# A change to a kernel

A Trainium2 kernel in Tile for eight cores. Each change is traced through the code before it is run; then its result is given, and at the end why.

## The inputs

From the reference program:

~~~python
D_MODEL = 1024
BATCH = 1
SEQ = 512
DEPTH = 2
GRID_W = 64
CTX_LEN = 256
MIX_W = D_MODEL
N_MIXERS = 4
GROUP_W = MIX_W // N_MIXERS
HEAD_DIM = 64
A_HEADS = GROUP_W // HEAD_DIM
A_KV_HEADS = A_HEADS // 2
A_WINDOW = 128
A_BLOCK = 128
B_CHUNK = 128
B_GROUPS = 4
B_GROUP_W = GROUP_W // B_GROUPS
C_POOLS = (2, 4, 8, 16)
C_GROUP_W = GROUP_W // len(C_POOLS)
D_HEADS = GROUP_W // HEAD_DIM
D_WIN_ROWS = 8
D_WIN_COLS = 16
FF_DIM = ((8 * D_MODEL + 3 * 256 - 1) // (3 * 256)) * 256
ROPE_BASE = 10000.0
NORM_EPS = 1e-6
NEG_INF = -1e30
IN_WIDTHS = (A_HEADS * HEAD_DIM, A_KV_HEADS * HEAD_DIM, A_KV_HEADS * HEAD_DIM,
             GROUP_W, GROUP_W,
             GROUP_W,
             D_HEADS * HEAD_DIM, D_HEADS * HEAD_DIM, D_HEADS * HEAD_DIM)
IN_TOTAL = sum(IN_WIDTHS)
kernel_name = "hymba_style_hybrid_dit_block"
_drawn_inputs = setup_float32
def setup_float32(seed: int = 0) -> dict:
    key = jax.random.key(0)
    ks = jax.random.split(key, 24)
    f32 = jnp.float32
    def nrm(k, shape, s):
        return jax.random.normal(k, shape, f32) * s
    D, L = D_MODEL, DEPTH
    return {
        "x": nrm(ks[0], (BATCH, SEQ, D), 1.0),
        "c": nrm(ks[1], (BATCH, D), 1.0),
        "ctx": nrm(ks[2], (BATCH, CTX_LEN, D), 1.0),
        "c_ctx": nrm(ks[3], (D,), 1.0),
        "w_mod": nrm(ks[4], (L, D, 6 * D), 0.5 * D ** -0.5),
        "b_mod": nrm(ks[5], (L, 6 * D), 0.02),
        "g_mix": 1.0 + nrm(ks[6], (L, D), 0.05),
        "g_ffn": 1.0 + nrm(ks[7], (L, D), 0.05),
        "w_in": nrm(ks[8], (L, D, IN_TOTAL), D ** -0.5),
        "w_out": nrm(ks[9], (L, MIX_W, D), MIX_W ** -0.5),
        "a_q_gain": 1.0 + nrm(ks[10], (L, HEAD_DIM), 0.05),
        "a_k_gain": 1.0 + nrm(ks[11], (L, HEAD_DIM), 0.05),
        "a_sink": nrm(ks[12], (L, A_HEADS), 0.5),
        "b_v_gain": 1.0 + nrm(ks[13], (L, GROUP_W), 0.05),
        "b_w_s": nrm(ks[14], (L, B_GROUPS, B_CHUNK, B_CHUNK), B_CHUNK ** -0.5),
        "b_b_s": 1.0 + nrm(ks[15], (L, B_GROUPS, B_CHUNK), 0.02),
        "c_w_pool": nrm(ks[16], (L, len(C_POOLS), C_GROUP_W, C_GROUP_W), C_GROUP_W ** -0.5),
        "c_scale": 1.0 + nrm(ks[17], (L, GROUP_W), 0.1),
        "d_q_gain": 1.0 + nrm(ks[18], (L, HEAD_DIM), 0.05),
        "d_k_gain": 1.0 + nrm(ks[19], (L, HEAD_DIM), 0.05),
        "d_rpb": nrm(ks[20], (L, D_HEADS, 2 * D_WIN_ROWS - 1, 2 * D_WIN_COLS - 1), 0.1),
        "w_gate": nrm(ks[21], (L, D, FF_DIM), D ** -0.5),
        "w_up": nrm(ks[22], (L, D, FF_DIM), D ** -0.5),
        "w_down": nrm(ks[23], (L, FF_DIM, D), FF_DIM ** -0.5),
    }
def setup_float32(seed=0):
    import zlib
    import numpy as np
    out = dict(_drawn_inputs(seed))
    spreads = {}
    factors = {'ctx': 2.943,
     'g_mix': 3.296,
     'g_ffn': 2.693,
     'a_q_gain': 8.0,
     'a_k_gain': 8.0,
     'a_sink': 8.0,
     'b_v_gain': 7.296,
     'b_b_s': 8.0,
     'c_scale': 3.061,
     'd_q_gain': 8.0,
     'd_k_gain': 8.0,
     'd_rpb': 39.765}
    for name, (base, spread) in spreads.items():
        noise = np.random.default_rng([zlib.crc32(name.encode()), seed]).standard_normal(out[name].shape)
        drawn = base * np.exp(spread * noise) if base else spread * noise
        out[name] = __import__('jax').numpy.asarray(drawn.astype(out[name].dtype))
    for name, factor in factors.items():
        out[name] = (out[name] * factor).astype(out[name].dtype)
    return out
def setup_inputs():
    return {k: jnp.asarray(v).astype(jnp.bfloat16) for k, v in setup_float32(0).items()}
~~~

## The kernel

This version passes the check below. Parts that the changes do not touch are left out, as marked.

~~~python
import numpy as np
import concourse.bass as bass
from concourse import mybir
BF = mybir.dt.bfloat16
F32 = mybir.dt.float32
AF = mybir.ActivationFunctionType
OP = mybir.AluOpType
AXL = mybir.AxisListType
AX = ("core_a", "core_b", "hbm")
GRP = [list(range(8))]
NEG = -1e30
def input_shard_spec():
# ... lines 13 to 25 left out
def _tables():
# ... lines 27 to 63 left out
    t["msk"] = _bf(np.concatenate([mul[:, fl], add[:, fl]], axis=2))
# ... lines 65 to 76 left out
    pc = np.zeros((8, 128, 8), np.float32)
    for r in range(8):
        if r < 4:
            pc[r, :, r] = 1.0
            pc[r, :, 5] = 1.0
        else:
            pc[r, :, 4] = NEG
            pc[r, :, 6] = 1.0
    t["pc"] = pc
    return t
def kernel(tc, ins, outs):
    nc = tc.nc
    T = {k: nc.inline_tensor(v, name="tab_" + k) for k, v in _tables().items()}
    from contextlib import ExitStack
    with ExitStack() as es:
        W = es.enter_context(tc.sbuf_pool(name="W", bufs=1))
        A = es.enter_context(tc.sbuf_pool(name="A", bufs=1))
# ... lines 94 to 96 left out
        PC = es.enter_context(tc.psum_pool(name="PC", bufs=2))
        dram = es.enter_context(tc.tile_pool(name="dram", bufs=1, space=bass.MemoryType.DRAM))
        def big():
            return PB.tile([128, 1024], F32, name="S")
        def sp(dt=F32):
            return PP.tile([128, 512 if dt == F32 else 1024], dt, name="pt")
        def sc(dt=F32):
            return PC.tile([128, 512 if dt == F32 else 1024], dt, name="bc")
        def exch(pairs, mode, stream=None, after=()):
            with ExitStack() as st:
                for t in after:
                    st.enter_context(tc.issue_after(t.ins))
# ... lines 109 to 115 left out
        gate = [None]
        def ld(out, in_, eng=None):
            d = (eng or nc.sync).dma_start(out=out, in_=in_)
            if gate[0] is not None:
                tc.add_manual_dep(d.ins, gate[0].ins.name, SYNC, reason="bulk load behind the exchange")
            return d
        pidS = nc.sync.partition_id()
        pidT = nc.tensor.partition_id()
        pidG = nc.gpsimd.partition_id()
        typ = pidS // 4
        c2 = W.tile([128, 2], BF, name="c2")
        nc.sync.dma_start(out=c2[:, 0:1], in_=ins["c"].rearrange("o d -> d o"))
        nc.scalar.dma_start(out=c2[:, 1:2], in_=ins["c_ctx"][:].rearrange("(d o) -> d o", o=1))
        wm0 = W.tile([128, 6144], BF, name="wm0", tag="wm")
        nc.sync.dma_start(out=wm0[:, 0:2048], in_=ins["w_mod"][0, :, 0:2048])
        cst = W.tile([128, 896], BF, name="cst")
        nc.scalar.dma_start(out=cst[:], in_=T["cst"][:, :])
# ... lines 133 to 135 left out
        nc.scalar.dma_start(out=xsh[0:64, :], in_=ins["x"][0])
        nc.scalar.dma_start(out=xsh[64:96, :], in_=ins["ctx"][0])
        vecr = W.tile([128, 128], BF, name="vecr")
        cs2 = W.tile([128, 2, 512], F32, name="cs2")
        cosT, sinT = cs2[:, 0, :], cs2[:, 1, :]
        pct = W.tile([128, 8], F32, name="pct")
        band = W.tile([128, 4, 96], BF, name="band")
        msk = W.tile([128, 2, 896], BF, name="msk")
        mulT, addT = msk[:, 0, :], msk[:, 1, :]
        vec2r = W.tile([16, 128], BF, name="vec2r")
        wqkv = [W.tile([128, 8, 192], BF, name=f"wqkv{l}") for l in range(2)]
        wbc = {}
# ... lines 148 to 156 left out
        rT = [W.tile([128, 896], BF, name=f"rT{l}") for l in range(2)]
        skr = W.tile([128, 2, 4], BF, name="skr")
        qoff = pidS * 64 + typ * 1024
        koff = typ * (pidS * 64 + 1280) + (1 - typ) * ((pidS // 2) * 64 + 256)
        voff = typ * (pidS * 64 + 1536) + (1 - typ) * ((pidS // 2) * 64 + 384)
        qoff, koff, voff = [nc.sync.snap(nc.s_assert_within(v, 0, 1984)) for v in (qoff, koff, voff)]
        def load_qkv(l):
            wi = ins["w_in"][l].rearrange("(k p) f -> p k f", p=128)
            ld(wqkv[l][:, :, 0:64], wi[:, :, bass.ds(qoff, 64)])
            ld(wqkv[l][:, :, 64:128], wi[:, :, bass.ds(koff, 64)])
# ... lines 167 to 173 stand in the diff
            nc.vector.memset(rp[:], 0.0)
            nc.gpsimd.dma_start(out=rp[:, :, 48:79], in_=ins["d_rpb"][:, bass.ds(pidG % 4, 1)].rearrange("l h a b -> (h a) l b"))
            nc.gpsimd.dma_start(out=scr[:].rearrange("(l a b) -> a l b", l=2, a=16)[0:15], in_=rp[:])
        def load_rT(l, eng):
            for r2 in range(2):
                o = l * 2048 + (1 - r2) * 128
                src = scr[o:o + 1]
                src = bass.AP(tensor=src.tensor, offset=src.offset, ap=[[1, 64], [128, 14], [1, 64]])
                ld(rT[l][r2 * 64:(r2 + 1) * 64, :].rearrange("p (m c) -> p m c", c=64), src, eng)
        def load_small(l):
            ws = ins["b_w_s"][l]
            ld(wsr[l][0:64], ws[:, bass.ds((pidS % 2) * 64, 64), :].rearrange("g p q -> p g q"))
            ld(wsr[l][64:96], ws[:, bass.ds((pidS % 4) * 32, 32), :].rearrange("g p q -> p g q"))
            ld(bsr[l][:, 0:64], ins["b_b_s"][l][:, bass.ds((pidS % 2) * 64, 64)])
            ld(bsr[l][:, 64:96], ins["b_b_s"][l][:, bass.ds((pidS % 4) * 32, 32)])
            nc.gpsimd.memset(wpool[l][:], 0.0)
            for g2 in range(2):
                ld(wpool[l][g2 * 64:(g2 + 1) * 64, :, g2 * 64:(g2 + 1) * 64],
                   ins["c_w_pool"][l].rearrange("(a b) c d -> b c a d", b=2)[g2])
        def load_out(l):
            wo[l] = W.tile([128, 8, 1024], BF, name=f"wo{l}", tag="wo")
            w = ins["w_out"][l]
            ld(wo[l][:, 4:8, :], w[256:768, :].rearrange("(k p) n -> p k n", p=128))
            for half, base in ((0, 0), (1, 768)):
                v = w[base:base + 256, :].rearrange("(R j p) n -> j R p n", R=4, j=4)
                for j in range(4):
                    ld(wo[l][half * 64:(half + 1) * 64, j, :], v[j])
        def load_gu(l):
            ld(wg[l][:], ins["w_gate"][l].rearrange("(k p) f -> p k f", p=128))
            ld(wu[l][:], ins["w_up"][l].rearrange("(k p) f -> p k f", p=128))
# ... lines 204 to 224 stand in the diff
        nc.vector.memset(one1[:], 1.0)
        epst = W.tile([128, 1], F32, name="epst")
        nc.vector.memset(epst[:], 1e-6)
        act = nc.scalar.activation
        V = nc.vector
        mm = nc.tensor.matmul
        def lnexp():
            return nc.scalar.preload_act_table_set("natural_log_exp_and_others")
        HS = [slice(0, 4), slice(4, 8)]
        last = [None]
# ... lines 235 to 238 left out
        def modulation(l, wm, s0, s1):
            return mod_send(l, mod_mm(wm, s0, s1), s0, s1)
        def mod_mm(wm, s0, s1):
            n = (s1 - s0) * 8
            ps = sc()
# ... lines 244 to 247 left out
        def mod_send(l, ps, s0, s1):
# ... lines 249 to 252 left out
            return mg, send([(mg[:], mp[:], "R p f -> S p R f")], "repeat", stream="m")
        def mod_finish(l, mg, s0, s1):
            n = (s1 - s0) * 8
            md = mod[l][:, s0:s1].rearrange("p s k v -> p (s k v)")
            V.tensor_reduce(md, mg[:].rearrange("p r f -> p f r"), AXL.X, OP.add)
            mv = mod[l][:, s0:s1].rearrange("p s k v -> p (s k) v")
            b = vec[:, l * 48 + s0 * 8:l * 48 + s1 * 8].unsqueeze(2).to_broadcast([128, n, 2])
            V.tensor_add(mv, mv, b)
            for s, gb in ((1, 96), (4, 112)):
                if s0 <= s < s1:
                    v = mod[l][:, s]
                    g = vec[:, gb + l * 8:gb + l * 8 + 8].unsqueeze(2).to_broadcast([128, 8, 2])
                    V.scalar_tensor_tensor(v, v, 1.0, g, OP.add, OP.mult)
        def bc(l, s, v, n, h):
            return mod[l][:, s, 4 * h:4 * h + 4, v].unsqueeze(2).to_broadcast([128, 4, n])
        class Norm:
# ... lines 269 to 281 left out
            def sums(self):
                ps = sc() if self.n == 64 else sp()
                for k in range(8):
                    mm(ps[:, 0:self.n], ones, self.sq[:, k, :], start=k == 0, stop=k == 7)
                act(self.r[:], ps[:, 0:self.n], AF.Ln, bias=epst[:])
                act(self.r[:], self.r[:], AF.Exp, scale=-0.5)
# ... lines 288 to 292 left out
            def fin(self):
                n, v = self.n, self.v
                H = [A.tile([128, 4, 16 + 8 * n], BF, name=f"H{self.tag}{h}") for h in range(2)]
                prs = []
                for h, ks in enumerate(HS):
                    in1 = bc(self.l, self.s_sc, v, n, h) if self.early else self.rb()
                    V.tensor_tensor(self.a[:, ks], self.a[:, ks], in1, OP.mult)
                    V.tensor_tensor(self.hT[:, ks], self.a[:, ks], bc(self.l, self.s_sh, v, n, h), OP.add)
                    if self.pads:
                        nc.gpsimd.memset(H[h][:, :, 0:8], 0.0)
                        nc.gpsimd.memset(H[h][:, :, 8 + 8 * n:16 + 8 * n], 0.0)
                    prs.append((H[h][:, :, 8:8 + 8 * n], self.hT[:, ks, :], "R p k t -> S p k (R t)"))
                tr = send(prs, "repeat", stream="c" if v else None)
                return self.hT, H, tr
        vec2 = W.tile([128, 16], F32, name="vec2")
        def prep_gain(l, d):
            gq = W.tile([128, 1], F32, name=f"gq{l}")
            g2 = W.tile([128, 1], F32, name=f"g2{l}")
            V.tensor_mul(gq[:], vec2[:, 10 + l:11 + l], pct[:, 5:6])
            V.tensor_mul(g2[:], vec2[:, 12 + l:13 + l], pct[:, 6:7])
# ... lines 313 to 317 left out
        def prep_bias(l, d):
            skf = W.tile([128, 1], F32, name=f"skf{l}")
            sk = W.tile([128, 1], BF, name=f"sk{l}")
            t4 = W.tile([128, 4], F32, name=f"t4{l}")
            V.tensor_tensor(t4[:], skr[:, l, :], pct[:, 0:4], OP.mult)
            V.tensor_reduce(skf[:], t4[:], AXL.X, OP.add)
            V.tensor_add(sk[:], skf[:], pct[:, 4:5])
            TT = W.tile([128, 896], BF, name=f"TT{l}")
            V.tensor_tensor(TT[:], rT[l][:], mulT, OP.mult)
            V.tensor_tensor(TT[:], TT[:], addT, OP.add)
            d.update(TT=TT, sk=sk)
        def prep_bc(l, d):
            wsT = W.tile([128, 4, 96], BF, name=f"wsT{l}")
            tp = sc(BF)
            for g in range(4):
                nc.tensor.transpose(tp[:, g * 96:(g + 1) * 96], wsr[l][:, g, :], ident[0:96, 0:96])
            V.tensor_copy(wsT[:].rearrange("p g t -> p (g t)"), tp[:, 0:384])
            bsb = W.tile([128, 2, 96], F32, name=f"bsb{l}")
            ps = sc()
            for gp in range(2):
                mm(ps[:, gp * 96:(gp + 1) * 96], sel[:, gp, :], bsr[l][:], start=True, stop=True)
            V.tensor_copy(bsb[:].rearrange("p g t -> p (g t)"), ps[:, 0:192])
            d.update(wsT=wsT, bsb=bsb)
        class QK:
            def __init__(self, l, H, n, pr, tag):
                self.l, self.H, self.n, self.pr = l, H, n, pr
                self.ss = {}
                Tn = 8 * n
                self.ps = [big(), big()] if n == 64 else [sp()]
                self.sq = A.tile([128, Tn], BF, name=f"qsq{n}")
                self.sd = A.tile([128, Tn], F32, name=f"qsd{n}")
                self.q = A.tile([64, Tn], BF, name=f"qT{tag}")
                self.k = A.tile([64, Tn], BF, name=f"kT{tag}")
                if n == 64:
                    self.qn = A.tile([128, Tn], BF, name="qn")
                    self.t1 = A.tile([128, Tn], F32, name="t1")
            def p(self, i):
                return self.ps[i][:, 0:256]
            def proj(self, i):
                for k in range(8):
                    mm(self.p(i), wqkv[self.l][:, k, 0:128], self.H[k // 4][:, k % 4, 8 + 256 * i:264 + 256 * i], start=k == 0, stop=k == 7)
            def square(self, i):
                c = slice(256 * i, 256 * i + 256)
                act(self.sq[:, c], self.p(i), AF.Square)
                if self.n == 64:
                    nc.scalar.copy(self.qn[:, c], self.p(i))
                    V.scalar_tensor_tensor(self.t1[:, c], self.p(i), self.pr["gq"][:], cosT[:, c], OP.mult, OP.mult)
            def sums(self, i):
                c = slice(256 * i, 256 * i + 256)
                ss = self.ss[i] = sp() if self.n == 64 else self.ps[i]
                mm(ss[:, 256:512], oblk, self.sq[:, c], start=True, stop=True)
                if self.n == 64:
                    mm(ss[:, 0:256], self.pr["rg"][:], self.qn[:, c], start=True, stop=True)
                act(self.sd[:, c], ss[:, 256:512], AF.Ln, bias=epst[:])
                act(self.sd[:, c], self.sd[:, c], AF.Exp, scale=-0.5)
            def rope(self, i):
                c = slice(256 * i, 256 * i + 256)
                t2 = A2.tile([128, 256], F32, name="t2")
                V.tensor_tensor(t2[:], self.ss[i][:, 0:256], sinT[:, c], OP.mult)
                V.tensor_tensor(self.t1[:, c], self.t1[:, c], t2[:], OP.add)
            def fin(self, i):
                c = slice(256 * i, 256 * i + 256)
                if self.n == 64:
                    V.tensor_tensor(self.k[:, c], self.t1[64:128, c], self.sd[64:128, c], OP.mult)
                    V.tensor_tensor(self.q[:, c], self.t1[0:64, c], self.sd[0:64, c], OP.mult)
                else:
# ... lines 384 to 398 stand in the diff
                self.pr, self.q, self.kts, self.vts, self.TT, self.asrc, self.n = pr, q, kts, vts, TT, asrc, n
                self.nk = sum(w for _, w in kts)
                self.rbo = 896 if n == 64 else 384
                self.S_, self.st, self.P, self.pt, self.PT, self.D, self.rb = {}, {}, {}, {}, {}, {}, {}
            def S(self, i, js=None):
                if i not in self.S_:
                    self.S_[i] = big() if self.n == 64 else sc()
                S = self.S_[i]
                o = 0
                for j, (kT, w) in enumerate(self.kts):
                    if js is None or j in js:
                        hasb = self.TT is not None and j == 0
                        if hasb:
                            b0 = 384 - 128 * i
                            mm(S[:, o:o + w], flip, self.TT[:, b0:b0 + w], start=True, stop=False)
                        mm(S[:, o:o + w], self.q[:, i * 128:(i + 1) * 128], kT[:, 0:w], start=not hasb, stop=True)
                    o += w
                if js is None or len(self.kts) - 1 in js:
                    mm(S[:, o:o + 1], ident, self.pr["sk"][:], start=True, stop=True)
            def sm(self, i):
                S, nk = self.S_[i], self.nk
                st = self.st[i] = A2.tile([128, 4], F32, name="st")
                V.tensor_reduce(st[:, 0:1], S[:, 0:nk + 1], AXL.X, OP.max, negate=True)
                P = self.P[i] = A2.tile([128, nk + 1], BF, name=f"P{self.n}")
                act(P[:], S[:, 0:nk + 1], AF.Exp, bias=st[:, 0:1], accum_out=st[:, 1:2])
            def T(self, i):
                nk = self.nk
                nkt = nk // 128
                st, S = self.st[i], self.S_[i]
# ... lines 428 to 430 left out
                pt = sp(BF)
# ... lines 432 to 436 left out
                mm(S[0:64, self.rbo:self.rbo + 128], one1[:], D[:], start=True, stop=True)
# ... lines 438 to 440 left out
                nc.scalar.copy(rb[:], S[0:64, self.rbo:self.rbo + 128])
                nc.scalar.copy(PT[:, hk:nkt], pv[:, hk:nkt])
            def pv(self, i):
                nd = 128 // self.n
                ps = sp()
                for kt, (v, vi) in enumerate(self.vts):
                    mm(ps[0:64, 0:128], v[:, vi, :], self.PT[i][:, kt, :], start=kt == 0, stop=kt == len(self.vts) - 1)
                V.tensor_tensor(self.asrc[:, i * nd:(i + 1) * nd, :], ps[0:64, 0:128].rearrange("p (s t) -> p s t", s=nd),
                                self.rb[i][:].rearrange("p (s t) -> p s t", s=nd), OP.mult)
            def send(self, tag):
                att = A.tile([128, 4, self.n], BF, name=f"att{tag}", tag=f"att{self.n}")
                tr = send([(att[:], self.asrc[:], "R (j p) S t -> S (R p) j t")], "rearrange", stream="c" if self.n == 32 else None)
                return att, tr
        class Mix:
            def __init__(self, l, pr, streams):
                self.l, self.pr, self.streams = l, pr, streams
# ... lines 457 to 460 left out
                self.vps = sc()
                self.ups = sc()
                self.cps, self.cins = {}, {}
            def uv(self, j):
                l = self.l
                hT, H, n = self.streams[j]
                o = self.offs[j]
                dv = 2 if n == 64 else 4
                for k in range(8):
                    mm(self.vps[:, j * 256:j * 256 + 256], H[k // 4][:, k % 4, bass.ds((pidT // dv) * 128 + 8, 128)],
                       wbc[l][:, k, 256:512], start=k == 0, stop=k == 7)
                for m in range(2):
                    for k in range(8):
                        mm(self.ups[:, m * 96 + o:m * 96 + o + n], wbc[l][:, k, m * 128:(m + 1) * 128], hT[:, k, :], start=k == 0, stop=k == 7)
            def gelu(self):
                ns, Wd = len(self.streams), self.Wd
                act(self.gv[:, 0:ns], self.vps[:].rearrange("p (a b) -> p a b", a=2)[:, 0:ns], AF.Gelu_apprx_tanh)
                act(self.u[:, :, 0:Wd], self.ups[:, 0:192].rearrange("p (m t) -> p m t", m=2)[:, :, 0:Wd], AF.Gelu_apprx_tanh)
                lnexp()
            def c(self, j):
                hT, H, n = self.streams[j]
                w = n + 16
                cps = sc()
                for k in range(8):
                    mm(cps[0:w, 0:256], H[k // 4][:, k % 4, bass.ds(pidT * n, w)], wbc[self.l][:, k, 512:768], start=k == 0, stop=k == 7)
                self.cps[j] = cps
# ... lines 487 to 493 stand in the diff
                for j in range(len(self.streams)):
                    bs = A.tile([128, 6], F32, name=f"bst{j}")
                    V.bn_stats(bs[:], self.gv[:, j])
                    mv = A.tile([128, 4], F32, name=f"bmv{j}")
                    V.bn_aggr(mv[:, 0:2], bs[:])
                    act(mv[:, 2:3], mv[:, 1:2], AF.Ln, bias=epst[:])
                    act(mv[:, 3:4], mv[:, 2:3], AF.Exp, scale=-0.5)
                    mvs.append(mv)
                self.mvs = mvs
            def vhat(self):
                for j, mv in enumerate(self.mvs):
                    vh = A.tile([128, 256], BF, name=f"vh{j}")
                    V.tensor_scalar(vh[:], self.gv[:, j], mv[:, 0:1], mv[:, 3:4], OP.subtract, OP.mult)
                    self.vh.append(vh)
            def pool(self):
                l, Wd = self.l, self.Wd
                pps = sc()
                for j, ((hT, H, n), o) in enumerate(zip(self.streams, self.offs)):
                    cin = self.cins[j]
                    for g in range(4):
                        mm(pps[(g % 2) * 64:(g % 2) * 64 + 64, (g // 2) * 96 + o:(g // 2) * 96 + o + n],
                           cin[:, g * 64:(g + 1) * 64], band[0:n + 16, g, o:o + n], start=True, stop=True)
# ... lines 516 to 518 left out
            def z(self):
                l, Wd = self.l, self.Wd
                zps = sc()
                zv = zps[:, 0:192].rearrange("p (m t) -> p m t", m=2)
                for (hT, H, n), o, vh in zip(self.streams, self.offs, self.vh):
                    for g in range(4):
                        mm(zv[(g % 2) * 64:(g % 2) * 64 + 64, g // 2, o:o + n], vh[:, g * 64:(g + 1) * 64],
                           self.pr["wsT"][:, g, o:o + n], start=True, stop=True)
                ops_ = sc()
# ... lines 528 to 533 left out
                for gp in range(2):
                    V.scalar_tensor_tensor(zt[:, gp, 0:Wd], zv[:, gp, 0:Wd], vec2[:, 6 + 2 * l + gp:7 + 2 * l + gp],
                                           self.pr["bsb"][:, gp, 0:Wd], OP.mult, OP.add)
                V.tensor_tensor(mb[:, 0:2, 0:Wd], zt[:, :, 0:Wd], self.u[:, :, 0:Wd], OP.mult)
        class Out:
            def __init__(self, l, mb, o, xt, n, tag):
# ... lines 540 to 542 left out
                self.ps = [(big() if n == 64 else sc())[:, 0:4 * n].rearrange("p (d t) -> p d t", d=4) for _ in range(2)]
# ... lines 544 to 555 left out
                ks = HS[h]
                V.tensor_tensor(self.x1[:, ks], self.ps[h], bc(self.l, 2, self.v, self.n, h), OP.mult)
                V.tensor_tensor(self.x1[:, ks], self.x1[:, ks], self.xt[:, ks], OP.add)
        class FFN:
            def __init__(self, l, H, n, xt, chunks=None):
                self.l, self.H, self.n, self.xt = l, H, n, xt
                self.v = 0 if n == 64 else 1
                self.Tn = 8 * n
                self.av = A.tile([128, 3, self.Tn], BF, name=f"act{n}")
                self.x2 = A.tile([128, 8, n], F32, name="x2x" if n == 64 else "x2c")
                self.chunks = chunks or [[0, 1, 2, 3], [4, 5, 6, 7]]
# ... lines 567 to 578 stand in the diff
                    mm(self.ps[f][0:M, o:o + self.Tn], wt[:, k, f * 128:f * 128 + M], self.H[k // 4][:, k % 4, 8:8 + self.Tn], start=k == 0, stop=k == 7)
            def silu(self, f):
                M = 128 if f < 2 else 96
                ps, Tn = self.ps[f], self.Tn
                if self.n == 64:
                    s = A2.tile([128, Tn], BF, name="sg")
                    act(s[0:M], ps[0:M, 0:Tn], AF.Silu)
                    V.tensor_tensor(self.av[0:M, f, :], ps[0:M, Tn:2 * Tn], s[0:M], OP.mult)
                    return
                t = self.t[f] = A2.tile([128, Tn], F32, name="sgc")
                V.tensor_scalar(t[0:M], ps[0:M, 0:Tn], -1.0, 43.0, OP.mult, OP.min)
                act(t[0:M], t[0:M], AF.Exp)
                act(t[0:M], t[0:M], AF.Ln, bias=1.0)
                act(t[0:M], t[0:M], AF.Exp, scale=-1.0)
            def gate(self, f):
                M = 128 if f < 2 else 96
                ps, Tn, t = self.ps[f], self.Tn, self.t[f]
                V.tensor_tensor(t[0:M], ps[0:M, 0:Tn], t[0:M], OP.mult)
                V.tensor_tensor(self.av[0:M, f, :], ps[0:M, Tn:2 * Tn], t[0:M], OP.mult)
            def down(self, c, d):
                ch = self.chunks[c]
                if d == 0:
                    self.src = A.tile([128, 8, len(ch), self.n], BF, name=f"ds{self.n}{c}", tag=f"ds{self.n}{c}" if c < 2 else "ds320")
                dt = ch[d]
                ps = sp() if self.n == 64 or d % 2 else sc()
# ... lines 604 to 610 stand in the diff
                return send([(dst[:], self.src[:], "R p S d t -> S p R d t")], "rearrange",
                            stream="c" if self.n == 32 else (None, "b", "d")[c])
            def reduce(self, c):
                ch = self.chunks[c]
                n, x2, dc = self.n, self.x2, len(ch)
                ps = big()
                for r in range(8):
                    mm(ps[:, 0:dc * n], ident, self.dst[c][:, r].rearrange("p d t -> p (d t)"), start=r == 0, stop=r == 7)
                for o in range(0, dc, 4):
                    ks = slice(ch[o], ch[o] + min(4, dc))
                    m = ks.stop - ks.start
# ... lines 622 to 628 stand in the diff
        act(cs[:], c2[:], AF.Silu)
        lnexp()
        mg, trm = modulation(0, wm0, 0, 2)
        load_rT(0, nc.gpsimd)
        xT = A.tile([128, 8, 64], F32, name="xT0")
        xTc = A.tile([128, 8, 32], F32, name="xT0c")
        tp = sc(BF)
        for k in range(8):
            nc.tensor.transpose(tp[:, k * 96:(k + 1) * 96], xsh[:, k * 128:(k + 1) * 128], ident[0:96, 0:96])
        tv = tp[:, 0:768].rearrange("p (k t) -> p k t", k=8)
        V.tensor_copy(xT[:], tv[:, :, 0:64])
# ... lines 640 to 645 left out
            ncx.half(h)
        nx.sums()
        ncx.sums()
        tp = sc(BF)
        nc.tensor.transpose(tp[:, 0:128], vecr[:], ident)
        vec = W.tile([128, 128], F32, name="vec")
        V.tensor_copy(vec[:], tp[:, 0:128])
        nx.pre()
        ncx.pre()
        mod_finish(0, mg, 0, 2)
# ... lines 656 to 665 stand in the diff
        ld(band[:].rearrange("p a b -> p (a b)"), T["band"][bass.ds(pidS, 1)].rearrange("o p g f -> (o p) (g f)"))
        load_out(0)
        load_gu(0)
        load_rT(1, nc.sync)
        tp = sc(BF)
        nc.tensor.transpose(tp[:, 0:16], vec2r[:], ident[0:16, 0:16])
        V.tensor_copy(vec2[:], tp[:, 0:16])
        prs = [dict(), dict()]
# ... lines 674 to 694 stand in the diff
            at.T(0)
            at.T(1)
            f[1]()
            at.S(2)
            at.sm(2)
            at.pv(0)
            at.S(3)
            at.sm(3)
            at.pv(1)
            f[2]()
            at.T(2)
            at.T(3)
            f[3]()
# ... lines 708 to 743 stand in the diff
            ld(wm1[:, h * 2048:(h + 1) * 2048], ins["w_mod"][1, :, h * 2048:(h + 1) * 2048])
        gate[0] = tra
        load_dn(0)
        mx.pool()
        mx.z()
        atc.S(0)
        atc.S(1)
        ox = Out(0, mx.mb, 0, xT, 64, "x0")
        ox.mbpart()
        mod_finish(0, later[0], 2, 6)
        atc.sm(0)
        atc.sm(1)
        atc.T(0)
        atc.T(1)
# ... lines 758 to 765 left out
        nx.sums()
        mps = mod_mm(wm1, 0, 6)
        _, H2x, trx = nx.fin()
        mg1, _ = mod_send(1, mps, 0, 6)
        oc = Out(0, mx.mb, 64, xTc, 32, "c0")
        oc.mbpart()
        ncx = Norm(0, oc.x1, 32, 3, 4, "c")
        for h in range(2):
            oc.attpart(attc, h)
            ncx.half(h)
        ncx.sums()
        _, H2c, trc = ncx.fin()
        gate[0] = trc
        load_qkv(1)
        load_uv(1)
# ... lines 781 to 806 stand in the diff
        fx.reduce(0)
        nx.half(0)
        for d in range(4, 8):
            fc.down(0, d)
        fc.a2a(0)
# ... lines 812 to 817 stand in the diff
        load_out(1)
        load_gu(1)
        fc.reduce(0)
        ncx = Norm(1, fc.x2, 32, 0, 1, "c")
        ncx.half(0)
        ncx.half(1)
# ... lines 824 to 849 stand in the diff
        mx.pool()
        mx.z()
        ox = Out(1, mx.mb, 0, fx.x2, 64, "x1")
        ox.mbpart()
        nx = Norm(1, ox.x1, 64, 3, 4, "x")
        for h in range(2):
            ox.attpart(att, h)
            nx.half(h)
# ... lines 858 to 864 stand in the diff
            w = len(ch)
            xb = A2.tile([128, w, 64], BF, name="xb")
            V.tensor_copy(xb[:], fx.x2[:, ch[0]:ch[0] + w])
            tp = sc(BF)
            for k in range(w):
                nc.tensor.transpose(tp[0:64, k * 128:(k + 1) * 128], xb[:, k, :], ident)
            osrc = A2.tile([64, 128 * w], BF, name="osrc")
            V.tensor_copy(osrc[:], tp[0:64, 0:128 * w])
            og = W.tile([64, 8, 128 * w], BF, name=f"og{c}", tag=("wm", "wbc", "wo")[c])
            send([(og[:], osrc[:], "R p f -> S p R f")], "repeat", stream=("o", "p", "q")[c])
            nc.sync.dma_start(out=outs[0][0].rearrange("(r t) d -> t r d", r=8)[:, :, ch[0] * 128:(ch[0] + w) * 128], in_=og[:])
~~~

## The check

Each version is built for the chip and then run in the instruction-level simulator with its race detector on. The run must end, and the outputs must be finite and agree with the reference within bounds. A version can fail by a data race, a semaphore race, a deadlock, NaN or inf, wrong values, a read of memory that it has not written, or a refusal by the build. The simulator fills memory that was never written with NaN and refuses most reads of bytes that still belong to an earlier tile. Tile gives a tile its slot at its first write; tiles of one tag take their slots in the order in which the code first writes them, while other ready work may be reordered; a deadlock over slots is found when the kernel is built.

## Change 1, to the kernel above

~~~diff
--- before.py
+++ after.py
@@ -167,7 +167,8 @@
             ld(wqkv[l][:, :, 128:192], wi[:, :, bass.ds(voff, 64)])
         def load_uv(l):
             wbc[l] = W.tile([128, 8, 768], BF, name=f"wbc{l}", tag="wbc")
-            ld(wbc[l][:, :, 0:512], ins["w_in"][l].rearrange("(k p) f -> p k f", p=128)[:, :, 512:1024])
+            for h in (1, 0):
+                ld(wbc[l][:, :, 256 * h:256 * h + 256], ins["w_in"][l].rearrange("(k p) f -> p k f", p=128)[:, :, 512 + 256 * h:768 + 256 * h])
         def load_c(l):
             ld(wbc[l][:, :, 512:768], ins["w_in"][l].rearrange("(k p) f -> p k f", p=128)[:, :, 1024:1280])
         def load_rpb():
@@ -204,21 +205,12 @@
         def load_dn(l):
             ld(wd[l][:, 0:2, :], ins["w_down"][l][0:256].rearrange("(k p) f -> p k f", p=128))
             ld(wd[l][0:96, 2, :], ins["w_down"][l][256:352])
+        nc.vector.memset(vec2r[:], 0.0)
         load_rpb()
         ld(cs2[:].rearrange("p a b -> p (a b)"), T["cs"][bass.ds(typ, 1)].rearrange("o p f -> (o p) f"))
         ld(vecr[0:96, :], ins["b_mod"].rearrange("l (k p) -> (l k) p", p=128))
         ld(vecr[96:112, :], ins["g_mix"].rearrange("l (k p) -> (l k) p", p=128))
         ld(vecr[112:128, :], ins["g_ffn"].rearrange("l (k p) -> (l k) p", p=128))
-        nc.vector.memset(vec2r[:], 0.0)
-        ld(vec2r[10:12, 0:64], ins["a_q_gain"][:, :])
-        ld(vec2r[10:12, 64:128], ins["a_k_gain"][:, :])
-        ld(vec2r[12:14, 0:64], ins["d_q_gain"][:, :])
-        ld(vec2r[12:14, 64:128], ins["d_k_gain"][:, :])
-        ld(vec2r[2:6, :], ins["c_scale"].rearrange("l (k p) -> (l k) p", p=128))
-        ld(vec2r[6:10, :], ins["b_v_gain"].rearrange("l (k p) -> (l k) p", p=128))
-        ld(pct[:], T["pc"][bass.ds(pidS, 1)].rearrange("o p f -> (o p) f"))
-        sk_ap = ins["a_sink"][:, :]
-        ld(skr[:], bass.AP(tensor=sk_ap.tensor, offset=sk_ap.offset, ap=[[0, 128], [4, 2], [1, 4]]))
         ENG = mybir.EngineType
         es.enter_context(tc.manual_schedule(engines={ENG.PE, ENG.Activation, ENG.DVE, ENG.SP}))
         one1 = W.tile([128, 64], BF, name="one1")
@@ -384,15 +376,15 @@
                     gq = self.pr["gq"]
                     V.scalar_tensor_tensor(self.k[:, c], self.p(i)[64:128], gq[64:128], self.sd[64:128, c], OP.mult, OP.mult)
                     V.scalar_tensor_tensor(self.q[:, c], self.p(i)[0:64], gq[0:64], self.sd[0:64, c], OP.mult, OP.mult)
-        def v_proj(l, H, n, tag, pool=None):
+        def v_proj(l, H, n, tag, on_act=False):
             nt = 8 * n // 128
-            ps = (pool or sp)()
+            ps = sp()
             for t in range(nt):
                 for k in range(8):
                     mm(ps[:, t * 64:(t + 1) * 64], H[k // 4][:, k % 4, 8 + 128 * t:136 + 128 * t],
                        wqkv[l][:, k, 128:192], start=k == 0, stop=k == 7)
             v = A.tile([128, nt, 64], BF, name=f"v{tag}")
-            V.tensor_copy(v[:].rearrange("p a b -> p (a b)"), ps[:, 0:nt * 64])
+            (nc.scalar.copy if on_act else V.tensor_copy)(v[:].rearrange("p a b -> p (a b)"), ps[:, 0:nt * 64])
             return v
         class Att:
             def __init__(self, pr, q, kts, vts, TT, asrc, n):
@@ -487,7 +479,7 @@
             def cin(self, j):
                 w = self.streams[j][2] + 16
                 cin = self.cins[j] = A.tile([w, 256], BF, name=f"cin{w - 16}")
-                V.tensor_copy(cin[:], self.cps[j][0:w, 0:256])
+                nc.scalar.copy(cin[:], self.cps[j][0:w, 0:256])
             def ln(self):
                 self.vh = []
                 mvs = []
@@ -567,12 +559,10 @@
                 self.dst = []
                 self.ps = {}
                 self.t = {}
-            def up(self, f, w, nwarm=0):
+            def up(self, f, w):
                 M = 128 if f < 2 else 96
                 if w == 0:
                     self.ps[f] = big() if self.n == 64 else (big() if f else sc())
-                    if nwarm:
-                        warm(self.ps[f], nwarm)
                 o = w * self.Tn
                 wt = (wg, wu)[w][self.l]
                 for k in range(8):
@@ -604,7 +594,7 @@
                 for f in range(3):
                     M = 128 if f < 2 else 96
                     mm(ps[:, 0:self.Tn], wd[self.l][0:M, f, dt * 128:(dt + 1) * 128], self.av[0:M, f, :], start=f == 0, stop=f == 2)
-                (V.tensor_copy if d % 2 else nc.scalar.copy)(self.src[:, :, d, :], ps[:, 0:self.Tn].rearrange("p (s t) -> p s t", s=8))
+                (nc.scalar.copy if d % 2 else V.tensor_copy)(self.src[:, :, d, :], ps[:, 0:self.Tn].rearrange("p (s t) -> p s t", s=8))
             def a2a(self, c):
                 dst = A.tile([128, 8, len(self.chunks[c]), self.n], BF, name=f"dd{self.n}{c}", tag=f"dd{self.n}{c}" if c < 2 else "dd320")
                 self.dst.append(dst)
@@ -622,7 +612,8 @@
                     g = mod[self.l][:, 5, ks, self.v].unsqueeze(2).to_broadcast([128, m, n])
                     V.tensor_tensor(x2[:, ks], ps[:, o * n:(o + m) * n].rearrange("p (d t) -> p d t", d=m), g, OP.mult)
                     V.tensor_tensor(x2[:, ks], x2[:, ks], self.xt[:, ks], OP.add)
-        def warm(ps, n):
+        def warm(n):
+            ps = sc()
             for _ in range(n):
                 mm(ps[:, 0:512], ident, cst[:, 0:512], start=True, stop=True)
         cs = W.tile([128, 2], BF, name="cs")
@@ -656,10 +647,20 @@
         hTx, Hx, trx = nx.fin()
         hTc, Hc, trc = ncx.fin()
         gate[0] = trm
+        ld(msk[:].rearrange("p a b -> p (a b)"), T["msk"][bass.ds(typ, 1)].rearrange("o p f -> (o p) f"))
         load_qkv(0)
+        ld(vec2r[10:12, 0:64], ins["a_q_gain"][:, :])
+        ld(vec2r[10:12, 64:128], ins["a_k_gain"][:, :])
+        ld(vec2r[12:14, 0:64], ins["d_q_gain"][:, :])
+        ld(vec2r[12:14, 64:128], ins["d_k_gain"][:, :])
+        ld(vec2r[2:6, :], ins["c_scale"].rearrange("l (k p) -> (l k) p", p=128))
+        ld(vec2r[6:10, :], ins["b_v_gain"].rearrange("l (k p) -> (l k) p", p=128))
+        ld(pct[:], T["pc"][bass.ds(pidS, 1)].rearrange("o p f -> (o p) f"))
+        sk_ap = ins["a_sink"][:, :]
+        ld(skr[:], bass.AP(tensor=sk_ap.tensor, offset=sk_ap.offset, ap=[[0, 128], [4, 2], [1, 4]]))
+        gate[0] = trx
+        load_uv(0)
         gate[0] = trc
-        load_uv(0)
-        ld(msk[:].rearrange("p a b -> p (a b)"), T["msk"][bass.ds(typ, 1)].rearrange("o p f -> (o p) f"))
         load_c(0)
         ld(wm0[:, 2048:6144], ins["w_mod"][0, :, 2048:6144])
         load_small(0)
@@ -674,21 +675,29 @@
         prep_gain(0, prs[0])
         prep_gain(1, prs[1])
         nop = lambda: None
-        def qkv_x(l, Hx, pr, nwarm):
+        def qkv_x(l, Hx, pr):
             qx = QK(l, Hx, 64, pr, "x")
-            warm(qx.ps[0], nwarm)
             for i in range(2):
                 qx.proj(i)
                 qx.square(i)
             for i in range(2):
                 qx.sums(i)
-            if l == 0:
-                prep_bias(0, pr)
             for i in range(2):
                 qx.rope(i)
                 qx.fin(i)
-            return qx
+            vx = v_proj(l, Hx, 64, "x")
+            return qx, vx
+        def kv_c(l, Hc, pr):
+            qc = QK(l, Hc, 32, pr, "c")
+            qc.proj(0)
+            qc.square(0)
+            qc.sums(0)
+            qc.fin(0)
+            vc = v_proj(l, Hc, 32, "c", True)
+            return qc, vc
         def attention(at, f):
+            at.S(0)
+            at.S(1)
             at.sm(0)
             at.sm(1)
             f[0]()
@@ -708,36 +717,29 @@
             at.pv(2)
             at.pv(3)
         pr = prs[0]
-        qx = qkv_x(0, Hx, pr, 10)
+        prep_bias(0, pr)
+        warm(10)
+        qx, vx = qkv_x(0, Hx, pr)
+        qc, vc = kv_c(0, Hc, pr)
         mx = Mix(0, pr, [(hTx, Hx, 64), (hTc, Hc, 32)])
         mx.uv(0)
-        qc = QK(0, Hc, 32, pr, "c")
-        qc.proj(0)
-        qc.square(0)
-        qc.sums(0)
-        qc.fin(0)
-        mx.uv(1)
-        mx.gelu()
         asrc = A.tile([64, 8, 64], BF, name="asrc")
         asrcc = A.tile([64, 8, 32], BF, name="asrcc")
-        at = Att(pr, qx.q, [(qx.k, 512), (qc.k, 256)], None, pr["TT"], asrc, 64)
-        for i in range(2):
-            at.S(i)
-        vx = v_proj(0, Hx, 64, "x")
-        vc = v_proj(0, Hc, 32, "c")
         vcl = [(vc, i) for i in range(2)]
-        at.vts = [(vx, i) for i in range(4)] + vcl
+        at = Att(pr, qx.q, [(qx.k, 512), (qc.k, 256)], [(vx, i) for i in range(4)] + vcl, pr["TT"], asrc, 64)
         atc = Att(pr, qc.q, [(qc.k, 256)], vcl, None, asrcc, 32)
         later = []
-        def f1():
-            later.append(modulation(0, wm0, 2, 6)[0])
         def f2():
+            mx.c(0)
             mx.c(1)
             mx.cin(0)
             mx.cin(1)
+            later.append(modulation(0, wm0, 2, 6)[0])
+            mx.ln()
+        def f3():
             prep_bc(0, pr)
-            mx.ln()
-        attention(at, [lambda: mx.c(0), f1, f2, mx.vhat])
+            mx.vhat()
+        attention(at, [lambda: mx.uv(1), mx.gelu, f2, f3])
         att, tra = at.send("x0")
         wm1 = W.tile([128, 6144], BF, name="wm1", tag="wm")
         for h in range(3):
@@ -781,26 +783,38 @@
         load_small(1)
         fx = FFN(0, H2x, 64, ox.x1)
         fc = FFN(0, H2c, 32, oc.x1, [list(range(8))])
-        def up_x(fx, nwarm):
+        def up_x(fx, mid=nop):
             for f in range(3):
                 for w in range(2):
-                    fx.up(f, w, nwarm if f + w == 0 else 0)
+                    fx.up(f, w)
                 fx.silu(f)
+                if f == 0:
+                    mid()
             lnexp()
         def down(F):
             for c, ch in enumerate(F.chunks):
                 for d in range(len(ch)):
                     F.down(c, d)
                 F.a2a(c)
-        up_x(fx, 3)
-        mod_finish(1, mg1, 0, 6)
         prep_bias(1, prs[1])
+        warm(3)
+        up_x(fx, lambda: mod_finish(1, mg1, 0, 6))
         for f in range(3):
             for w in range(2):
                 fc.up(f, w)
-            fc.silu(f)
-            fc.gate(f)
-        down(fx)
+            if f < 2:
+                fc.silu(f)
+                fc.gate(f)
+        fx.down(0, 0)
+        fc.silu(2)
+        fx.down(0, 1)
+        fc.gate(2)
+        fx.down(0, 2)
+        fx.down(0, 3)
+        fx.a2a(0)
+        for d in range(4):
+            fx.down(1, d)
+        fx.a2a(1)
         for d in range(4):
             fc.down(0, d)
         nx = Norm(1, fx.x2, 64, 0, 1, "x", True)
@@ -812,6 +826,7 @@
         fx.reduce(1)
         nx.half(1)
         nx.sums()
+        warm(2)
         hTx, Hx, trx = nx.fin()
         gate[0] = trx
         load_c(1)
@@ -824,26 +839,19 @@
         ncx.sums()
         hTc, Hc, trc = ncx.fin()
         pr = prs[1]
-        qx = qkv_x(1, Hx, pr, 4)
+        prep_bc(1, pr)
+        warm(2)
+        qx, vx = qkv_x(1, Hx, pr)
+        qc, vc = kv_c(1, Hc, pr)
         mx = Mix(1, pr, [(hTx, Hx, 64)])
         mx.uv(0)
-        qc = QK(1, Hc, 32, pr, "c")
-        qc.proj(0)
-        qc.square(0)
-        qc.sums(0)
-        qc.fin(0)
-        mx.gelu()
-        at = Att(pr, qx.q, [(qx.k, 512), (qc.k, 256)], None, pr["TT"], asrc, 64)
-        for i in range(2):
-            at.S(i)
-        vx = v_proj(1, Hx, 64, "x")
-        vc = v_proj(1, Hc, 32, "c")
-        at.vts = [(vx, i) for i in range(4)] + [(vc, i) for i in range(2)]
+        at = Att(pr, qx.q, [(qx.k, 512), (qc.k, 256)], [(vx, i) for i in range(4)] + [(vc, i) for i in range(2)], pr["TT"], asrc, 64)
         def f2():
+            mx.c(0)
             mx.cin(0)
-            prep_bc(1, pr)
             mx.ln()
-        attention(at, [lambda: mx.c(0), nop, f2, mx.vhat])
+            warm(2)
+        attention(at, [nop, mx.gelu, f2, mx.vhat])
         att, tra = at.send("x1")
         gate[0] = tra
         load_dn(1)
@@ -858,7 +866,8 @@
         nx.sums()
         _, H2x, trx = nx.fin()
         fx = FFN(1, H2x, 64, ox.x1, [[0, 1, 2, 3], [4, 5], [6, 7]])
-        up_x(fx, 9)
+        warm(9)
+        up_x(fx)
         down(fx)
         for c, ch in enumerate(fx.chunks):
             fx.reduce(c)
~~~

### Trace

1. The hunks in order.
 - `load_uv`: one load becomes two of 256 columns.
 - Setup: the memset of `vec2r` moves up, and the loads of `vec2r`, `pct` and `skr` leave this place.
 - `v_proj`: always `sp()`, with an optional ScalarE copy.
 - `cin`: ScalarE copies from PSUM.
 - `up`: loses its warm matmuls.
 - `down`: swaps the copy engines.
 - `warm`: takes its own `sc()` tile.
 - Start: `msk` and the small loads go behind `trm`, and `load_uv(0)` behind `trx`.
 - `qkv_x` returns `vx` too; `kv_c` is new; `attention` issues S(0) and S(1) itself.
 - Layer 0: `uv(1)`, `gelu`, the c projections, `modulation` and `prep_bc` move into attention slots.
 - FFN 0: `mod_finish(1,...)` runs inside `up_x`; the last `fc.silu` and `fc.gate` interleave with `fx.down`.
 - Layer 1: `prep_bc` moves earlier and `warm(2)` calls are added; the final FFN has `warm(9)` ahead of it.

2. `load_uv`. For h=1 the target is 256:512 and the source 768:1024; for h=0 the target is 0:256 and the source 512:768. Together they cover the old 0:512 from 512:1024. The V half read by `uv` is `wbc[l][:, k, 256:512]`, and the U half is `m * 128` for m=0,1. The widths match. With tag "wbc" in a one-slot pool, layer 1's first write needs `wbc0` finished; its last reader is `mx.c(1)` in `f2`, well ahead of `load_uv(1)` on any path.

3. Moved loads: does any reader come before its writer? `vec2r` is fully zeroed by the memset, then six loads fill rows 2 to 13. `nc.tensor.transpose(tp[:, 0:16], vec2r[:], ...)` stands after all of them, and rows 0, 1, 14 and 15 hold zeros. `pct` is first read in `prep_gain(0, ...)`, after its load. `skr` and `mulT`/`addT` are first read in `prep_bias(0, pr)`, also later. The transpose that makes `vec` reads `vecr`, whose loads did not move. No NaN byte is exposed here.

4. Gates: can SP, whose order is fixed, block on something that itself needs SP later? The `trm` loads wait for the modulation exchange, made from `wm0[:, 0:2048]` and `c2`, loaded at the start. `load_uv(0)` waits for `trx`, the send in `nx.fin()`. Its printed inputs are `mod[0]` (through `mg` and `vec`) and x, whose loads precede the gate. Nothing behind the gate feeds `nx.fin`. `load_c(0)` and `wm0[:, 2048:6144]` wait for `trc`, in the same relation. `wm1`, tag "wm", needs `wm0` released by the second `modulation`, which, of SP's loads, needs only ones queued earlier, the wm0 load among them. No circular wait appears.

5. PC pool in layer 0, two slots. `warm(10)` takes one and frees it when its matmuls end. `mx.uv(0)` first writes `vps` and `ups`, filling both. Is an `sc()` written before `gelu` frees them? The work between is S(0), S(1) (`big`), sm, `uv(1)` into the same two tiles, and T(0), T(1) (`sp(BF)`). The next `sc()` is in `mx.c(0)` in `f2`, after `f[1] = mx.gelu`, which reads both. Then c(0) and c(1) take the slots. `cin(0)` and `cin(1)` release them before `mod_mm` writes a third. `prep_bc` writes two more after `mod_send`. `pool` and `z` come later. Had `c(0)` preceded `gelu`, PE would have stalled; it does not.

6. PP pool, whose count is left out; with two slots taken: ss0, ss1, vx, qc, vc, then the pt and pv tiles. vx waits for `sums(0)` and `rope(0)`, placed before `v_proj`. qc waits for `rope(1)`. vc waits for vx's DVE copy, which is coded earlier. The first T waits for `qc.fin(0)`. Every release is earlier in each engine's order.

7. Big tiles. `qx.ps` are finished in `square`, since for n=64 the sums use `sp()`. S(0) and S(1) take over; S(2) waits for T(0)'s `rb` copy. In FFN 0 the sequence is fx0, fx1, fx2, fc1, fc2, then `reduce(0)`. fx2 waits on `silu(0)`, fc1 on `silu(1)`, fc2 on `silu(2)`, and `reduce(0)` on `fc.gate(1)`; `reduce(1)` waits on `gate(2)`. All of these precede.

8. Delayed `fc.silu(2)` and `gate(2)`: the `sgc` tile of f=2 is first written after `gate(0)` and `gate(1)`, so even one buffer would serve. `fc.down(0,0)` reads `av[...,2,:]` after `gate(2)`. On DVE the order is down(0,0) copy, silu scaling, gate(2), down(0,2) copy; on ACT it is exp/ln/exp, down(0,1) copy. Each input comes from PE matmuls already issued or from an earlier step, so no cross-wait arises.

9. `mod_finish(1, mg1, 0, 6)` between fx's silu(0) and silu(1) makes DVE wait for the "m" exchange. That send was made from `mps` before `H2x` and does not need fx. Its consumer `Norm(1, ...)` comes later.

10. PSUM contents. `uv(1)` writes `vps` columns 256:512 with `start` at k=0. The Trainium skill's PSUM page says such a start clears bits over the whole bank but leaves data. The uv(0) groups were already closed, so their values stay. `gelu` reads two halves in layer 0, both written, and in layer 1 `ns` is 1 and only 0:256 is read. `ups` is read over Wd; that definition is left out, while the writes cover columns 0:96 in layer 0 and 0:64 in layer 1.

11. Legality of the new operands. ScalarE reads PSUM fp32 and writes bf16 SBUF in `cin` ([80,256] and [48,256]) and in vc's copy ([128,128]). The skill's PSUM page permits ScalarE reads; the output is not in PSUM. VectorE copies in `down` take one PSUM input. `warm` writes 512 fp32, one bank, never read.

12. Activation tables: the new `gelu` place has `lnexp()` inside it, then `sm(2)` exps. Silu in `up_x` ends with `lnexp()`, and fc uses Exp and Ln only after that. Values do not depend on the order.

13. Layer 1. `prep_bc(1, pr)` reads `wsr[1]` and `bsr[1]`, filled by the earlier `load_small(1)`. Its two `sc()` tiles free after DVE copies, then `warm(2)`. `uv(0)` fills both slots; `gelu` in f[1] frees them ahead of `c(0)`; `warm(2)` in `f2` takes a slot after c(0). The `warm(2)` after `nx.sums()` waits at most for a `fc.down(0,6)` copy on DVE, already queued ahead of `reduce(1)`. The `kTc`, `qTc` and `vc` names reuse layer 0 slots whose readers `at` and `atc` are done.

14. Weighing: no new name lacks a writer, no index shifts, and SBUF tiles do not grow. The riskiest new access is `mx.c(0)` claiming a PC slot held by `vps`, closed by `f[1]` being `mx.gelu` ahead of `f2`. Residual doubt lies in left-out lines of `send`, `T` and the pool counts. The forecast is that the version passes.

Verdict before the run: it passes the check (chance of passing: 86 in 100).

### Result

The version passed the check.

## Why change 1 passed

A near version deadlocked:

~~~text
concourse.bass_interp.DeadlockException: Deadlock detected!
Tile og1_2240 (needed by I-2242, InstRemoteDMABroadcastHostgenTriggerAnt from kernel.py::109) is waiting for a slot of tag 'wbc' of pool 'W' (bufs=1); all of that tag's slots are held by wbc1_1226.
Tile bc_1761 (needed by I-1762, InstMatmult from kernel.py::324) is waiting for a slot of tag 'bc' (without tag= or offset=, a tile's tag is its name) of pool 'PC' (bufs=2); all of that tag's slots are held by bc_1734, bc_1735.
If the tiles on a line above must be live at the same time, raise bufs= for their tag or give some of them another tag.
[cut]
~~~

From that version to this one:

~~~diff
--- before.py
+++ after.py
@@ -211,4 +211,5 @@
         ld(vecr[0:96, :], ins["b_mod"].rearrange("l (k p) -> (l k) p", p=128))
         ld(vecr[96:112, :], ins["g_mix"].rearrange("l (k p) -> (l k) p", p=128))
+        ld(vecr[112:128, :], ins["g_ffn"].rearrange("l (k p) -> (l k) p", p=128))
         ENG = mybir.EngineType
         es.enter_context(tc.manual_schedule(engines={ENG.PE, ENG.Activation, ENG.DVE, ENG.SP}))
@@ -649,5 +650,4 @@
         ld(msk[:].rearrange("p a b -> p (a b)"), T["msk"][bass.ds(typ, 1)].rearrange("o p f -> (o p) f"))
         load_qkv(0)
-        ld(vecr[112:128, :], ins["g_ffn"].rearrange("l (k p) -> (l k) p", p=128))
         ld(vec2r[10:12, 0:64], ins["a_q_gain"][:, :])
         ld(vec2r[10:12, 64:128], ins["a_k_gain"][:, :])
@@ -840,4 +840,5 @@
         hTc, Hc, trc = ncx.fin()
         pr = prs[1]
+        prep_bc(1, pr)
         warm(2)
         qx, vx = qkv_x(1, Hx, pr)
@@ -845,5 +846,4 @@
         mx = Mix(1, pr, [(hTx, Hx, 64)])
         mx.uv(0)
-        prep_bc(1, pr)
         at = Att(pr, qx.q, [(qx.k, 512), (qc.k, 256)], [(vx, i) for i in range(4)] + [(vc, i) for i in range(2)], pr["TT"], asrc, 64)
         def f2():
@@ -852,5 +852,5 @@
             mx.ln()
             warm(2)
-        attention(at, [lambda: warm(2), mx.gelu, f2, mx.vhat])
+        attention(at, [nop, mx.gelu, f2, mx.vhat])
         att, tra = at.send("x1")
         gate[0] = tra
~~~

The decider is the order of `sc()` tiles. `PC` is `bufs=2`, all its tiles share the tag 'bc', and PE, ScalarE and VectorE keep the written order under `manual_schedule`.

In layer 1 `mx.uv(0)` fills both slots with `vps` and `ups`; only `mx.gelu`, slot `f[1]` of `attention`, reads and frees them. On ScalarE that gelu stands behind the exps of `sm(0)` and `sm(1)`, which need S(0) and S(1) from PE, and behind the copies of `T(0)` and `T(1)`, which need PE work issued after `f[0]`. Any `sc()` first written on PE between `uv(0)` and the last of that PE work closes a cycle.

The passing code puts `prep_bc(1, pr)` before `warm(2)` and `qkv_x`, where its tiles free through `V.tensor_copy`, and uses `nop` as `f[0]`.

The near version called `prep_bc(1, pr)` right after `mx.uv(0)`. The message shows it: bc_1761 waits while bc_1734 and bc_1735 hold the slots. The 24 matmuls of `uv(0)` and the tile `wsT` account for ids 1736 to 1760, so I-1762 is the first transpose of `prep_bc`. Its `lambda: warm(2)` in `f[0]` would also have asked for a third slot, ahead of the PE work of `T(0)` and `T(1)`; not run. The near version also loaded `vecr[112:128, :]` only after the transpose that makes `vec` reads it in the code, a separate fault that the message does not report.

og1_2240 waiting on wbc1_1226 is downstream: `mx.c(0)`, the last reader of `wbc1`, comes later on PE. The rule comes from code and message. No further program was built to isolate it.

On a chip. No chip run of this version is shown, and a pass in the simulator leaves that open.

The trace in hindsight. The forecast was right. Step 13 decided it for the moved `prep_bc`, and step 3 covers the load of `vecr`; step 13 says: "Its two `sc()` tiles free after DVE copies", then `uv(0)` fills both slots and `gelu` frees them ahead of `c(0)`. Step 5 established the same order for layer 0, and step 14, which names no layer, called `mx.c(0)` taking a slot held by `vps` the riskiest access.

Step 9 is false: "That send was made from `mps` before `H2x`". `mod_mm` precedes `nx.fin()`, but `mg1, _ = mod_send(1, mps, 0, 6)` follows it. The send still needs nothing from `fx`. Step 1 is also loose on layer 0: only `uv(1)` and `gelu` move into attention slots, while the c projections, `modulation` and `prep_bc` were already there and only change place.

Step 6 assumed two PP slots, and step 7 counted big tiles without a printed pool size. Steps 10 and 14 leaned on left-out lines. The pass settles these doubts for the build and the simulator.

To carry over. When a helper that takes pool tiles is moved within a fixed engine order, count the tag's live tiles at the new place and find the instruction that frees them. If the helper finds every slot of the tag held and that instruction waits for work queued behind the helper, the build finds a deadlock.
